# A change to a kernel

A Trainium2 kernel in raw Bass. Each change is traced through the code before it is run; then its result is given, and at the end why.

## The inputs

From the reference program:

~~~python
D_MODEL = 1024
BATCH = 1
SEQ = 256
DEPTH = 2
CHUNK = 64
Q_BLOCK = 128
P_DIM = 256
MLA_HEADS = 8
MLA_NOPE = 64
MLA_ROPE = 32
MLA_V = 64
Q_LORA = 256
KV_LORA = 256
ROPE_BASE = 10000.0
SB_HEADS = 8
SB_DIM = 64
FOX_HEADS = 16
FOX_DIM = 64
D_FF = ((-(-8 * D_MODEL // 3)) + 255) // 256 * 256
DEEPNORM_ALPHA = (2.0 * DEPTH) ** 0.25
DEEPNORM_BETA = (8.0 * DEPTH) ** -0.25
N_EVEN = (DEPTH + 1) // 2
N_ODD = DEPTH // 2
IN_A = Q_LORA + KV_LORA + MLA_ROPE
IN_B = 3 * SB_HEADS * SB_DIM
IN_C = 3 * FOX_HEADS * FOX_DIM + FOX_HEADS
MIX_A = MLA_HEADS * MLA_V + SB_HEADS * SB_DIM
MIX_C = FOX_HEADS * FOX_DIM
DEPTH_2 = 1
D_MIX = D_MODEL
RET_HEADS = 4
RET_DK = 128
RET_DV = 128
RET_CHUNK = 128
NSA_HEADS = 8
NSA_KV_GROUPS = 2
NSA_HPG = NSA_HEADS // NSA_KV_GROUPS
NSA_DH = 64
CMP_LEN = 32
CMP_STRIDE = 16
CMP_HID = 256
SEL_BLOCK = 64
SEL_TOPN = 16
WINDOW = 512
FORCED_SCORE = 1e9
ROPE_THETA = 10000.0
PEER_HEADS = 8
PEER_NKEYS = 128
PEER_TOPK = 16
PEER_DQ = 256
def setup_inputs(seed=0):
    out = dict(first_inputs(seed))
    for name, value in second_inputs(seed + 1).items():
        if name != "x":
            out[name + "_2"] = value
    return out
def setup_inputs(seed=0):
    import zlib
    import numpy as np
    out = dict(_drawn_inputs(seed))
    spreads = {}
    factors = {'a_q_norm': 8.0,
     'a_kv_norm': 8.0,
     'ple_b_gate': 8.0,
     'b_ada_2': 3.448,
     'g_norm_mix_2': 8.0,
     'pe_cmp_k_2': 8.0,
     'pe_cmp_v_2': 8.0,
     'w_cmp_k1_2': 3.569,
     'b_cmp_k1_2': 8.0,
     'w_cmp_k2_2': 3.546,
     'b_cmp_v1_2': 40.966,
     'g_norm_ffn_2': 7.647,
     'g_norm_final_2': 7.789}
    for name, (base, spread) in spreads.items():
        noise = np.random.default_rng([zlib.crc32(name.encode()), seed]).standard_normal(out[name].shape)
        drawn = base * np.exp(spread * noise) if base else spread * noise
        out[name] = __import__('jax').numpy.asarray(drawn.astype(out[name].dtype))
    for name, factor in factors.items():
        out[name] = (out[name] * factor).astype(out[name].dtype)
    return out
~~~

## The kernel

This version passes the check below. Parts that the changes do not touch are left out, as marked.

~~~python
from contextlib import ExitStack
import numpy as np
import concourse.bass as bass
from concourse import mybir
F32 = mybir.dt.float32
F32R = mybir.dt.float32r
U32 = mybir.dt.uint32
ALU = mybir.AluOpType
ACT = mybir.ActivationFunctionType
AX = mybir.AxisListType
ENG = mybir.EngineType
P = 128
S = 256
NT = S // P
D = 1024
KD = D // P
HALF = 512
# ... lines 18 to 20 left out
NH = 8
DH = 64
FOXH = 16
CHUNK = 64
NOPE, ROPE = 64, 32
QKD = NOPE + ROPE
# ... lines 27 to 40 left out
BIG = 1.0e30
TINY = float(np.finfo(np.float32).tiny)
KEEP = {}
# ... lines 44 to 60 left out
class Lane:
    def __init__(self, nc, engine, name):
        self.e, self.sem, self.n, self.seen = engine, nc.alloc_semaphore(f"{name}_done"), 0, {}
    def did(self, instruction):
        instruction.then_inc(self.sem, 1)
        self.n += 1
        return (self.sem, self.n)
    def wait(self, *results):
        for r in results:
            if r is None:
                continue
            sem, value = r
            if self.seen.get(id(sem), 0) < value:
                self.e.wait_ge(sem, value)
                self.seen[id(sem)] = value
def build(nc, a, out):
# ... lines 77 to 79 left out
    T, C, V, G = pe.e, act.e, dve.e, pool.e
    lanes = (pe, act, dve, pool)
    base = ExitStack()
    def barrier(who=lanes):
        for lane in who:
            lane.wait(*[(o.sem, o.n) for o in lanes if o.n], used_to_now())
    def release():
        barrier((act, dve, pool))
    def sb(stack, name, shape, dt=F32):
        return stack.enter_context(nc.sbuf_tensor(name, shape, dt))
    def load(engine, dst, src, name):
        sem = nc.alloc_semaphore(f"ld_{name}")
        engine.dma_start(dst, src).then_inc(sem, 16)
        return (sem, 16)
    bank = [base.enter_context(nc.psum_tensor(f"bank{i}", [P, HALF], F32))[:, :] for i in range(8)]
# ... lines 95 to 97 left out
    xh = sb(base, "xh", [P, KD, S], F32R)
    xl = sb(base, "xl", [P, KD, S], F32R)
# ... lines 100 to 105 left out
    ident = keep[:, slice(*KEEP["ident"])]
    iota = keep[:, slice(*KEEP["iota"])]
    ones = keep[:, slice(*KEEP["ones"])]
    def vcol(name, k=0, n=1):
        return vec[:, VEC[name][0] + k:VEC[name][0] + k + n]
# ... lines 111 to 161 left out
        T.matmul(o, left[0], right[0], start=start, stop=False, skip_group_check=True)
        T.matmul(o, left[0], right[1], start=False, stop=False, skip_group_check=True)
        return T.matmul(o, left[1], right[0], start=False, stop=stop, skip_group_check=True)
    operand = {"ready": []}
# ... lines 166 to 168 left out
    def project(left, nk, dst, width=HALF, need=None, hold=False):
        per = PIECE // width
        for k0 in range(0, nk, per):
            def products(h, l, k0=k0):
                for kk in range(min(per, nk - k0)):
                    k = k0 + kk
                    if left[0] is xh:
                        need_x(k)
                    if need:
                        need(k)
                    for t in range(NT):
                        ts = slice(t * P, (t + 1) * P)
                        last = mm3(dst[t], (left[0][:, k, ts], left[1][:, k, ts]),
                                   (h[:, kk * width:(kk + 1) * width], l[:, kk * width:(kk + 1) * width]),
                                   k == 0, k == nk - 1)
                return last
            done = step(products, hold=hold and k0 + per >= nk)
        return done
    def feature_piece(dst, low=V):
        def products(h, l):
            for k in range(KD):
                need_x(k)
                last = mm3(dst, (h[:, k * P:(k + 1) * P], l[:, k * P:(k + 1) * P]),
                           (xh[:, k, :], xl[:, k, :]), k == 0, k == KD - 1)
            return last
        return step(products, low)
    ada = {"next": None, "turn": 0, "every": 2}
    def ada_step():
        n = ada["next"]
        ada["turn"] += 1
        if n is None or n > 6 * KD or not ada["every"] or ada["turn"] % ada["every"]:
            return
        if n < 6 * KD:
            act.wait(ada["done"][n - 2] if n >= 2 else None)
            C.dma_start(ada["tile"][n % 2][:, :], a["w_ada"][n]).then_inc(ada["sem"][n % 2], 16)
        if n >= 1:
            m = n - 1
            t = ada["tile"][m % 2]
            dve.wait((ada["sem"][m % 2], 16 * (m // 2 + 1)), ada["cond"])
            ada["done"].append(dve.did(V.tensor_tensor_reduce(
                out=t[:, :], in0=t[:, :], in1=ada["silu_c"][:, :], scale=1.0, scalar=0.0,
                op0=ALU.mult, op1=ALU.add, accum_out=mod[:, m:m + 1])))
        ada["next"] = n + 1
# ... lines 212 to 232 left out
    def split_banks(banks, turned, gain=None, bias=None, tmp=None):
# ... lines 234 to 254 left out
                operand["ready"].append(dve.did(V.tensor_tensor(xl[:, 2 * i:2 * i + 2, :], src, xh[:, 2 * i:2 * i + 2, :],
                                                                ALU.subtract)))
# ... lines 257 to 261 left out
    def name(s):
        uid[0] += 1
        return f"{s}_{uid[0]}"
# ... lines 265 to 273 left out
    def layer_norm_into_x(z, st, stats_done, g, b, rows, scope):
# ... lines 275 to 286 left out
        normed = []
# ... lines 288 to 292 left out
        turned = turn_tokens(z, bank[4:8], normed)
        lo = split_banks(bank[4:8], turned, lambda k: vcol(g, k), lambda k: vcol(b, k), tmp)
        pool.wait(*normed)
        G.wait_ge(*lo)
        for t in range(NT):
            m = pool.did(G.tensor_tensor(x[:, t, :], z[:, t, :], rows[0], ALU.mult))
            pool.wait(m)
            xd = pool.did(G.tensor_tensor(x[:, t, :], x[:, t, :], rows[1], ALU.add))
        return lo, xd
    def rope(dst, src, cos, sin, h, d, scope_tiles, ready, free=None):
        ta, tb = scope_tiles
        hd = d // 2
        cb = cos.unsqueeze(1).broadcast_to([P, h, d])
        s1 = sin[:, 0:hd].unsqueeze(1).broadcast_to([P, h, hd])
        s2 = sin[:, hd:d].unsqueeze(1).broadcast_to([P, h, hd])
        tav = ta[:, 0:h * d].rearrange("p (h d) -> p h d", h=h)
        tbv = tb[:, 0:h * d].rearrange("p (h d) -> p h d", h=h)
        dve.wait(*ready, free)
        V.tensor_tensor(tav, src, cb, ALU.mult)
        V.tensor_tensor(tbv[:, :, 0:hd], src[:, :, hd:d], s1, ALU.mult)
        m = dve.did(V.tensor_tensor(tbv[:, :, hd:d], src[:, :, 0:hd], s2, ALU.mult))
        pool.wait(m)
        return pool.did(G.tensor_tensor(dst, tav, tbv, ALU.add)), m
    def values(o_banks, col, dv, w, v):
        T.matmul(o_banks[0][:, col:col + dv], w[:, 0:P], v[0], start=True, stop=True, skip_group_check=True)
        T.matmul(o_banks[1][:, col:col + dv], w[:, P:2 * P], v[0], start=True, stop=False, skip_group_check=True)
        return T.matmul(o_banks[1][:, col:col + dv], w[:, 2 * P:3 * P], v[1], start=False, stop=True,
                        skip_group_check=True)
    def head_region(b, h):
        return b[(h % 2) * DH:(h % 2 + 1) * DH, (h // 2 % 2) * S:(h // 2 % 2 + 1) * S]
    def values_T(o, w, v, first=True, last=True):
        T.matmul(o, v[0], w[:, 0:S], start=first, stop=False, skip_group_check=True)
        return T.matmul(o[:, P:S], v[1], w[:, S:384], start=False, stop=last, skip_group_check=True)
    def new_operand():
        operand["ready"] = [None] * (KD // 2)
    def deliver(j, b, done):
        src = b[:, :].rearrange("p (a t) -> p a t", a=2)
        act.wait(done)
        hi = act.did(C.activation(xh[:, 2 * j:2 * j + 2, :], src, ACT.Copy))
# ... lines 332 to 416 stand in the diff
        sc = [sb(scope, f"{n}_s{i}", [P, 384]) for i in range(2)]
        pr = [sb(scope, f"{n}_p{i}", [P, 384]) for i in range(3)]
        pt = [sb(scope, f"{n}_t{i}", [P, 384]) for i in range(2)]
        nm = sb(scope, f"{n}_m", [P, len(units), NT])
        sums = sb(scope, f"{n}_sum", [P, len(units), NT])
        rec = sb(scope, f"{n}_rec", [P, len(units), NT])
        expd, normed, turned, moved, valued = {}, {}, {}, {}, {}
        for st in range(len(units) + 3):
            u = st
            if u < len(units):
                _, q, k, v, gate, _, _, ready = units[u]
                b = scores[u % 2]
                pe.wait(masked.get(u - 2), *ready())
                T.matmul(b[:, 0:P], q[:, 0:P], k[:, 0:P], start=True, stop=True, skip_group_check=True)
                scored = pe.did(T.matmul(b[:, P:3 * P], q[:, P:2 * P], k, start=True, stop=True,
                                         skip_group_check=True))
                dve.wait(scored, expd.get(u - 2))
                masked[u] = dve.did(V.scalar_tensor_tensor(sc[u % 2][:, :], b[:, 0:384], scale, mask,
                                                           ALU.mult, ALU.add))
                V.wait_ge(*masked[u])
                V.tensor_reduce(nm[:, u, 0:1], sc[u % 2][:, 0:P], AX.X, ALU.max, negate=True)
                mx = dve.did(V.tensor_reduce(nm[:, u, 1:2], sc[u % 2][:, P:384], AX.X, ALU.max, negate=True))
                act.wait(mx, turned.get(u - 3))
# ... lines 440 to 444 left out
            if 0 <= u < len(units):
                gate = units[u][4]
                V.wait_ge(*expd[u])
# ... lines 448 to 453 left out
                pool.wait(m, expd[u])
# ... lines 455 to 459 left out
            if 0 <= u < len(units):
                b = turns[u % 2]
                pe.wait(*normed[u], moved.get(u - 2))
# ... lines 463 to 465 left out
                lane = dve if u % 2 else act
                lane.wait(turned[u], valued.get(u - 2))
                if u % 2:
                    moved[u] = dve.did(V.tensor_copy(pt[u % 2][:, :], b[:, 0:384]))
                else:
                    moved[u] = act.did(C.activation(pt[u % 2][:, :], b[:, 0:384], ACT.Copy))
# ... lines 472 to 481 stand in the diff
                if h % 4 == 3 and last_of_head:
                    taken[h // 4] = give(h // 4, b, closing(h // 4) if closing else valued[u])
            fill(st)
        return scope
    def pair_turn(dst, src, ready, banks, scale=1.0):
        done = {}
        for j in range(len(src) // 2):
            b = banks[j % len(banks)]
            pe.wait(*ready, done.get(j - len(banks)))
            for kk in range(2):
                for t in range(NT):
                    s = src[2 * j + kk](t)
                    last = T.transpose(b[0:s.shape[1], kk * S + t * P:kk * S + (t + 1) * P], s, ident)
            tr = pe.did(last)
            rows = s.shape[1]
            act.wait(tr)
            done[j] = act.did(C.activation(dst[0:rows, 2 * j:2 * j + 2, :],
                                           b[0:rows, :].rearrange("p (a t) -> p a t", a=2), ACT.Copy,
                                           scale=scale))
        return done[len(src) // 2 - 1]
    early = ExitStack()
    con = sb(early, "con", [P, EARLY["_size"]])
    def cst(nm_, lo=0, n=None):
        b0, e0 = EARLY[nm_]
        return con[:, b0 + lo:(e0 if n is None else b0 + lo + n)]
    layers = ExitStack()
    rows = sb(layers, "rows", [P, 5, D])
    ada["tile"] = [sb(layers, f"ada{i}", [P, D]) for i in range(2)]
    ada["sem"] = [nc.alloc_semaphore(f"ada_landed{i}") for i in range(2)]
    ada["silu_c"] = sb(layers, "silu_c", [P, D])
# ... lines 512 to 515 left out
    for j in range(KD // 2):
        js = slice(2 * j, 2 * j + 2)
        act.wait(ld_xt[j])
        hi = act.did(C.activation(xh[:, js, :], xt_f[:, js, :], ACT.Copy))
        dve.wait(hi)
        operand["ready"].append(dve.did(V.tensor_tensor(xl[:, js, :], xt_f[:, js, :], xh[:, js, :], ALU.subtract)))
# ... lines 522 to 525 left out
    def load_behind(used, dst, src, nm_):
        G.wait_ge(s_used, used)
        return load(G, dst, src, nm_)
    ld_con = load_behind(1, con[:, :], a["early"], "early")
    ld_x = load_behind(3, x[:, :, :], a["x_tm"], "x_tm")
    later = {}
    def mixer_a():
        scope = ExitStack()
        sbv = sb(scope, "sb_v", [P, NT, HALF])
        va = sb(scope, "va", [P, NT, HALF])
        qT = sb(scope, "qa_T", [P, NH, S])
# ... lines 537 to 697 stand in the diff
        qT = sb(scope, "foxq_T", [P, FOXH, S])
        kT = sb(scope, "foxk_T", [P, FOXH, S])
        vv = sb(scope, "fox_v", [P, NT, D])
        fz = sb(scope, "fox_f", [FOXH, S])
        fa = sb(scope, "fox_a", [FOXH, S])
# ... lines 703 to 712 left out
        ab = act.did(C.activation(fa[:, :], fz[:, :], ACT.Abs))
        C.wait_ge(*ab)
        ex = act.did(C.activation(fe[:, :], fa[:, :], ACT.Exp, scale=-1.0))
        C.wait_ge(*ex)
        ln = act.did(C.activation(fe[:, :], fe[:, :], ACT.Ln, bias=1.0))
        V.wait_ge(*ln)
# ... lines 719 to 722 left out
        cum = dve.did(V.tensor_scalar(fcum[:, :], fcum[:, :], -float(DH ** 0.5), None, ALU.mult))
        G.wait_ge(*cum)
# ... lines 725 to 728 left out
        mixed, masked, split_mix = {}, {}, {}
        def two_k(dst, j, left, need, hold=False):
# ... lines 731 to 741 left out
        def give(j, b, done):
            src = b[:, :].rearrange("p (a t) -> p a t", a=2)
            C.wait_ge(*done)
            hi = act.did(C.activation(mh[:, 2 * j:2 * j + 2, :], src, ACT.Copy))
            V.wait_ge(*hi)
            return dve.did(V.tensor_tensor(ml[:, 2 * j:2 * j + 2, :], src, mh[:, 2 * j:2 * j + 2, :], ALU.subtract))
        def v_piece(g, j):
            b = bank[6:8]
            if j == 0:
                pe.wait(copied.get("k"), copied.get("q"))
# ... lines 752 to 756 left out
        def head_piece(kind, m):
            b, dst = (bank[6], qT) if kind == "q" else (bank[7], kT)
            pe.wait(copied.get(kind), copied.get(("v", 0)), copied.get(("v", 1)))
# ... lines 760 to 764 left out
        def out_piece(g, j):
# ... lines 766 to 768 left out
            if j == 0 and g == 1:
                pe.wait(masked[FOXH - 2], masked[FOXH - 1])
# ... lines 771 to 776 left out
        def fill(st):
            if st % 2 and st < 17:
                ada_step()
            if st == 0:
                head_piece("q", 2)
                head_piece("k", 2)
            elif st < 3:
                head_piece("qk"[st - 1], 3)
            elif st < 7:
                v_piece(1, st - 3)
                if st == 6:
                    head_piece("q", 4)
            elif st < 13:
                if st == 7:
                    head_piece("k", 4)
                    head_piece("q", 5)
                else:
                    head_piece("kq"[st % 2], (st + 3) // 2)
            elif st < 16:
                out_piece(0, st - 13)
            else:
                out_piece(1, st - 16)
        units = [(h, qT[0:DH + 1, h, :], kT[0:DH + 1, h, :], [vv[:, s, h * DH:(h + 1) * DH] for s in range(2)],
                  None, True, True,
                  lambda h=h: (copied["q", h], copied["k", h], qone, ld_cum)) for h in range(FOXH)]
        inner = softmax_stream(units, cst("causal"), DH ** -0.5, bank[0:2], bank[2:4], bank[4:6], split_mix, give,
                               masked, fill)
# ... lines 804 to 861 left out
        sums = [bank[6], bank[7], bank[1], bank[4]]
# ... lines 863 to 892 left out
        done = []
# ... lines 894 to 916 left out
        scope = ExitStack()
        st = sb(scope, f"stats_mix{layer}", [P, NT, 2, 6])
# ... lines 919 to 930 left out
        lo, xd = layer_norm_into_x(z, st, sd, f"ln1_g{layer}", f"ln1_b{layer}", (rows[:, 0, :], rows[:, 1, :]), scope)
        scope.close()
        ada["every"] = 2
        scope = ExitStack()
        st = sb(scope, f"stats{layer}", [P, NT, 2, 6])
        ple_operand = ple_load(scope, layer)
        sd = ffn(z, st, scope, layer, xd)
        lo, xd = layer_norm_into_x(z, st, sd, f"ln2_g{layer}", f"ln2_b{layer}", (rows[:, 2, :], rows[:, 3, :]), scope)
# ... lines 939 to 950 left out
        done = ple(scope, layer, layer == 1, ple_operand, xd)
# ... lines 952 to 954 left out
    def rms_operand(scope, which, x_done, banks, sq=None):
# ... lines 956 to 972 left out
        normed = [act.did(C.activation(sq[:, 0, :], x[:, 0, :], ACT.Copy, scale=rr[:, 0:1])),
                  dve.did(V.tensor_scalar(sq[:, 1, :], x[:, 1, :], rr[:, 1:2], None, ALU.mult))]
        turned = turn_tokens(sq, banks, normed)
# ... lines 976 to 997 left out
    scope = ExitStack()
    ga1_row = sb(scope, "ga1", [P, D])
    row_diag = sb(scope, "row_diag", [P, KD, P])
    inner = ExitStack()
# ... lines 1002 to 1007 left out
    kdup = {n: sb(inner, f"kdup_{n}", [P, NT, 2, 2, DH]) for n in ("kc", "vc", "ks", "kw")}
# ... lines 1009 to 1015 left out
    kT = {n: sb(inner, f"kT_{n}", [P, 2, S]) for n in kdup}
# ... lines 1017 to 1047 left out
    zr = act.did(C.activation(zrow[:, :], vblk[0:1, 0, 0:2, :].rearrange("p a d -> p (a d)"), ACT.Copy))
    read, added, turned_in = {}, {}, {}
    def quarter(b, left, k0, need, hold=False):
# ... lines 1051 to 1080 left out
    def rotated_quarter(n, b, h, d, kind, y, r, free=None):
        rope_quarter(n, b, h, d, kind, y)
        pool.wait(free)
        added[n] = added["last"] = pool.did(G.tensor_tensor(rot[r][:, :, :].rearrange("p t c -> p (t c)"), rtab[0][:, :],
                                                            rtab[1][:, :], ALU.add))
    def turn_quarter(n, r, b, dst, free):
        pe.wait(added[n], free)
        for kk in range(2):
# ... lines 1089 to 1162 left out
        last = T.transpose(bank[5][:, S + t * 32:S + t * 32 + 3 * NH], gt_f[:, t * P:(t + 1) * P], ident[0:3 * NH, 0:3 * NH])
# ... lines 1164 to 1168 left out
    split_mix, masked, cmp_in, copied, decayed = {}, {}, {}, {}, {}
    def give(j, b, done):
        src = b[:, :].rearrange("p (a t) -> p a t", a=2)
        C.wait_ge(*done)
        hi = act.did(C.activation(mh[:, 2 * j:2 * j + 2, :], src, ACT.Copy))
        V.wait_ge(*hi)
        split_mix[j] = dve.did(V.tensor_tensor(ml[:, 2 * j:2 * j + 2, :], src, mh[:, 2 * j:2 * j + 2, :], ALU.subtract))
        return split_mix[j]
# ... lines 1177 to 1220 left out
    def cmp_keys(b):
        pe.wait(cmp_in["hid", "kc"], ld_cmp2)
# ... lines 1223 to 1271 left out
    def cmp_turn(b):
        pe.wait(cmp_in["weights"], cmp_in["scores"])
        for j in range(2):
            for t in range(NT):
                last = T.transpose(b[:, j * S + t * P:j * S + (t + 1) * P],
                                   pc_[:, t, 4 * j:4 * j + 4, :].rearrange("p h c -> p (h c)"), ident)
        p_ = pe.did(last)
# ... lines 1279 to 1285 stand in the diff
        pe.wait(cmp_in["turned"], cmp_in["v"])
        for pair_ in range(2):
            last = T.matmul(bank[4][:, pair_ * S:(pair_ + 1) * S], vblk[:, g, 2 * pair_:2 * pair_ + 2, :].rearrange("p h d -> p (h d)"),
                            pcT[:, g, :], start=False, stop=pair_ == 1, skip_group_check=True)
        return pe.did(last)
    def ret_scores(h, b, free):
        pe.wait(turned_in["rq0"], turned_in["rq1"], turned_in["rk0"], turned_in["rk1"] if h >= 2 else None, free)
        T.matmul(b[:, 0:S], rkT[:, h, 0:P], rqT[:, h, :], start=True, stop=True, skip_group_check=True)
        decayed["scores", h] = pe.did(T.matmul(b[:, S:384], rkT[:, h, P:S], rqT[:, h, P:S], start=True, stop=True,
                                               skip_group_check=True))
# ... lines 1296 to 1305 left out
    def ret_stats():
# ... lines 1307 to 1317 left out
        G.wait_ge(*e)
# ... lines 1319 to 1335 left out
        for kk in range(2):
# ... lines 1337 to 1345 left out
    def out_piece(g, half, free=None, hold=False):
        pe.wait(free)
        return quarter(outs_of[g], (mh, ml), 4 * half, lambda k: pe.wait(split_mix[k // 2]), hold)
# ... lines 1349 to 1432 left out
    units = []
    for h in range(NH):
        rows_ = slice((h % 2) * DH, (h % 2 + 1) * DH)
        for branch, kn, vt in ((1, "ks", nvs), (2, "kw", nvw)):
            units.append((h, nqT[rows_, h // 2, :], kT[kn][rows_, h // 4, :],
                          [vt[:, s_, (h // 4) * DH:(h // 4 + 1) * DH] for s_ in range(2)],
                          gt[:, :, branch * NH + h], branch == 1, branch == 2,
# ... lines 1440 to 1446 stand in the diff
    for g in range(4):
        if g == 3:
            out_piece(3, 0)
        y = out_piece(g, 1, hold=g == 3)
        gs = slice(g * QC, (g + 1) * QC)
# ... lines 1452 to 1456 left out
        xd = dve.did(V.tensor_tensor(x[:, :, gs], x[:, :, gs], resid[g % 2][:, :, :], ALU.add))
# ... lines 1458 to 1461 left out
    scope = ExitStack()
# ... lines 1463 to 1468 left out
    WA = sb(peer, "weighted", [P, NE, S])
# ... lines 1470 to 1493 left out
    moved, scored, copied = {}, {}, {}
    for st in range(2 * PH + 1):
        ph = st
        if ph < 2 * PH:
            b = bank[ph % 2]
            pe.wait(moved.get(ph - 2))
            if ph == 0:
                G.wait_ge(s_low, pos["q"] + AHEAD)
            y = feature_piece(b[:, 0:S], low=G)
            act.wait(y, scored.get(ph - 2))
# ... lines 1504 to 1507 left out
        pe.wait(moved[ph], ld_keys, copied.get(ph - 2))
# ... lines 1509 to 1512 left out
        scored[ph] = pe.did(last)
        act.wait(scored[ph], top.get(ph - 2))
# ... lines 1515 to 1530 left out
    def down(q, s, u, n, first=False):
# ... lines 1532 to 1553 left out
    TV = carve(NT, PH, TOPK)
# ... lines 1555 to 1580 left out
        s1 = dve.did(V.tensor_tensor(Wt[:, t, :, :], TV[:, t, :, :], TV[:, t, :, 0:1].broadcast_to([P, PH, TOPK]),
                                     ALU.subtract))
# ... lines 1583 to 1622 left out
    scope = ExitStack()
# ... lines 1624 to 1635 left out
    q1 = q0 + FIRST
# ... lines 1637 to 1661 left out
        lo = FIRST + g + 1
# ... lines 1663 to 1665 left out
        hi = FIRST + g + 1
        dst = WA[:, 0:hi, TB * g:TB * g + TB]
# ... lines 1668 to 1706 left out
    for lane in (act, dve):
        lane.wait((s_wc, ROUTES), (s_wm, ROUTES), (s_late, ROUTES - 1))
    route_scope.close()
    q1 = q1 + ROUTES
# ... lines 1711 to 1716 left out
    def weigh(q, s, u, n, first=False):
# ... lines 1718 to 1794 left out
    for t in range(NT):
        for g in range(2):
# ... lines 1797 to 1800 left out
            xd = dve.did(V.tensor_tensor(x[:, t, gs], x[:, t, gs], y[:, t, gs], ALU.add))
# ... lines 1802 to 1849 left out
def two_tiles(w):
    k, n = w.shape
    return w.reshape(k // 256, 2, P, n // HALF, HALF).transpose(3, 0, 2, 1, 4).reshape(-1, P, PIECE)
# ... lines 1853 to 1856 left out
def eight_tiles(w):
    w = np.pad(w, ((0, 0), (0, -w.shape[1] % P)))
    return w.reshape(KD, P, -1, P).transpose(2, 1, 0, 3).reshape(-1, P, PIECE)
def between(a, b):
    return np.stack([a, b], 1).reshape(-1, P, PIECE)
# ... lines 1862 to 1865 left out
    return [eight_tiles(w[:, 3 * D:]), v[0], *heads(0), *heads(1), *heads(2), *heads(3), v[1],
            *heads(4), *heads(5), *heads(6), *heads(7), w_out[[0, 1, 2, 4, 5, 6, 3, 7]]]
def layouts(i):
    g = {k: np.asarray(v) for k, v in i.items()}
    a_in, c_in, w2_in = g["a_w_in"][0], g["c_w_in"][0], g["w_in_2"][0]
# ... lines 1871 to 1876 stand in the diff
    kv = w2_in[:, 2560:3328].reshape(D, 6, P)
# ... lines 1878 to 1886 stand in the diff
           eight_tiles(w2_in[:, 3328:]), quarters(w2_in[:, 0:512]),
           four_tiles(g["w_cmp_v1_2"][0]), four_tiles(g["w_cmp_k1_2"][0]), quarters(w2_in[:, 512:2048]),
           quarters(g["w_out_2"][0])[[0, 2, 4, 1, 3, 5, 6, 7]],
           eight_tiles(g["w_peer_q_2"][0]), experts]
    stream = np.concatenate(seq)
# ... lines 1892 to 1904 left out
    k2, v2 = g["w_cmp_k2_2"][0], g["w_cmp_v2_2"][0]
# ... lines 1906 to 1927 left out
~~~

## The check

Each version is built for the chip and then run in the instruction-level simulator with its race detector on. The run must end, and the outputs must be finite and agree with the reference within bounds. A version can fail by a data race, a semaphore race, a deadlock, NaN or inf, wrong values, a read of memory that it has not written, or a refusal by the build. The simulator fills memory that was never written with NaN and refuses most reads of bytes that still belong to an earlier tile.

## Change 1, to the kernel above

~~~diff
--- before.py
+++ after.py
@@ -332,85 +332,6 @@
         dve.wait(hi)
         operand["ready"][j] = dve.did(V.tensor_tensor(xl[:, 2 * j:2 * j + 2, :], src, xh[:, 2 * j:2 * j + 2, :],
                                                       ALU.subtract))
-    def softmax_heads(units, mask, scale, base, ready, opened_by=None):
-        n = name("sm")
-        scope = ExitStack()
-        sc = [sb(scope, f"{n}_s{i}", [P, 384]) for i in range(3)]
-        pr = [sb(scope, f"{n}_p{i}", [P, 384]) for i in range(4)]
-        pt = [sb(scope, f"{n}_t{i}", [P, 384]) for i in range(2)]
-        nm = sb(scope, f"{n}_m", [P, len(units), NT])
-        sums = sb(scope, f"{n}_sum", [P, len(units), NT])
-        rec = sb(scope, f"{n}_rec", [P, len(units), NT])
-        masked, expd, normed, turned, moved, valued = {}, {}, {}, {}, {}, {}
-        pe.wait(*ready)
-        for st in range(len(units) + 4):
-            ada_step()
-            if st == 3 and opened_by:
-                opened_by()
-            u = st
-            if u < len(units):
-                _, q, k, v, extra, gate, _, _ = units[u]
-                b = bank[u % 3]
-                pe.wait(masked.get(u - 3))
-                ex = extra is not None
-                T.matmul(b[:, 0:P], q[:, 0:P], k[:, 0:P], start=True, stop=not ex, skip_group_check=True)
-                if ex:
-                    T.matmul(b[:, 0:P], extra[0], extra[1][:, 0:P], start=False, stop=True, skip_group_check=True)
-                last = T.matmul(b[:, P:3 * P], q[:, P:2 * P], k, start=not ex, stop=not ex, skip_group_check=True)
-                if ex:
-                    last = T.matmul(b[:, P:3 * P], extra[0], extra[1], start=False, stop=True, skip_group_check=True)
-                scored = pe.did(last)
-                dve.wait(scored, expd.get(u - 3))
-                masked[u] = dve.did(V.scalar_tensor_tensor(sc[u % 3][:, :], b[:, 0:384], scale, mask,
-                                                           ALU.mult, ALU.add))
-                dve.wait(masked[u])
-                V.tensor_reduce(nm[:, u, 0:1], sc[u % 3][:, 0:P], AX.X, ALU.max, negate=True)
-                mx = dve.did(V.tensor_reduce(nm[:, u, 1:2], sc[u % 3][:, P:384], AX.X, ALU.max, negate=True))
-                act.wait(mx, turned.get(u - 4))
-                C.activation(pr[u % 4][:, 0:P], sc[u % 3][:, 0:P], ACT.Exp, bias=nm[:, u, 0:1],
-                             accum_out=sums[:, u, 0:1])
-                expd[u] = act.did(C.activation(pr[u % 4][:, P:384], sc[u % 3][:, P:384], ACT.Exp,
-                                               bias=nm[:, u, 1:2], accum_out=sums[:, u, 1:2]))
-            u = st - 1
-            if 0 <= u < len(units):
-                gate = units[u][5]
-                dve.wait(expd[u])
-                m = dve.did(V.tensor_scalar(rec[:, u, :], sums[:, u, :], TINY, None, ALU.max))
-                dve.wait(m)
-                m = dve.did(V.reciprocal(rec[:, u, :], rec[:, u, :]))
-                if gate is not None:
-                    dve.wait(m)
-                    m = dve.did(V.tensor_tensor(rec[:, u, :], rec[:, u, :], gate, ALU.mult))
-                pool.wait(m, expd[u])
-                dve.wait(m)
-                normed[u] = [
-                    dve.did(V.tensor_scalar(pr[u % 4][:, 0:P], pr[u % 4][:, 0:P], rec[:, u, 0:1], None, ALU.mult)),
-                    pool.did(G.tensor_scalar(pr[u % 4][:, P:384], pr[u % 4][:, P:384], rec[:, u, 1:2], None, ALU.mult))]
-            u = st - 3
-            if 0 <= u < len(units):
-                b = bank[3 + u % 2]
-                pe.wait(*normed[u], moved.get(u - 2))
-                for c in range(3):
-                    last = T.transpose(b[:, c * P:(c + 1) * P], pr[u % 4][:, c * P:(c + 1) * P], ident)
-                turned[u] = pe.did(last)
-                lane = dve if u % 2 else act
-                lane.wait(turned[u], valued.get(u - 2))
-                if u % 2:
-                    moved[u] = dve.did(V.tensor_copy(pt[u % 2][:, :], b[:, 0:384]))
-                else:
-                    moved[u] = act.did(C.activation(pt[u % 2][:, :], b[:, 0:384], ACT.Copy))
-            u = st - 4
-            if 0 <= u < len(units):
-                h, _, _, v, _, _, first, last_of_head = units[u]
-                b = bank[5 + h // 4 % 2]
-                pe.wait(moved[u])
-                if h % 4 == 0 and first and h >= 8:
-                    pe.wait(operand["ready"][base // 2 + h // 4 - 2])
-                valued[u] = pe.did(values_T(head_region(b, h), pt[u % 2], v, first and not opened_by, last_of_head))
-                if h % 4 == 3 and last_of_head:
-                    deliver(base // 2 + h // 4, b, valued[u])
-        release()
-        scope.close()
     def softmax_stream(units, mask, scale, scores, turns, outs, taken, give, masked, fill, opened=None, closing=None):
         n = name("ss")
         scope = ExitStack()
@@ -472,10 +393,10 @@
             u = st - 3
             if 0 <= u < len(units):
                 h, _, _, v, _, first, last_of_head, _ = units[u]
-                b = outs[h // 4 % 2]
+                b = outs[h // 4 % len(outs)]
                 T.wait_ge(*moved[u])
                 if h % 4 == 0 and first:
-                    pe.wait(taken.get(h // 4 - 2))
+                    pe.wait(taken.get(h // 4 - len(outs)))
                     if opened:
                         opened(h // 4)
                 valued[u] = pe.did(values_T(head_region(b, h), pt[u % 2], v, first and not opened, last_of_head))
@@ -537,161 +458,198 @@
         kT = sb(scope, "ka_T", [P, NH, S])
         sqT = sb(scope, "sbq_T", [P, NH // 2, S])
         skT = sb(scope, "sbk_T", [P, NH // 2, S])
+        lz = sb(scope, "sb_l", [P, NH, 384])
+        az = [sb(scope, f"sb_a{i}", [P, 384]) for i in range(2)]
+        wz = [sb(scope, f"sb_w{i}", [P, 384]) for i in range(2)]
         heads_scope, scope = scope, ExitStack()
-        cT = sb(scope, "c_t", [P, 4, S])
         ch = sb(scope, "c_h", [P, 4, S], F32R)
         cl = sb(scope, "c_l", [P, 4, S], F32R)
         cn = sb(scope, "c_n", [P, NT, HALF])
         ss = sb(scope, "c_ss", [P, 2 * NT])
         sv = sb(scope, "c_sv", [P, 2 * NT])
         sr = sb(scope, "c_sr", [P, 2 * NT])
-        sbq = sb(scope, "sb_q", [P, NT, HALF])
-        sbk = sb(scope, "sb_k", [P, NT, HALF])
         qa = sb(scope, "qa", [P, NT, NH, QKD])
         ka = sb(scope, "ka", [P, NT, NH, QKD])
+        cT = qa[:, :, :, :].rearrange("p t h d -> p (t h d)")[:, 0:4 * S].rearrange("p (k t) -> p k t", k=4)
         kr_f = sb(scope, "kr_f", [ROPE, S])
         kr_t = sb(scope, "kr_t", [P, NT, ROPE])
         rt = [sb(scope, f"rope_a{i}", [P, HALF]) for i in range(2)]
+        moved, absd, ex = {}, {}, {}
+        def sb_piece(kind, m, b, free):
+            pe.wait(free)
+            y = feature_piece(bank[b][:, 0:S])
+            C.wait_ge(*y)
+            dst, scale = (sqT, DH ** -0.5) if kind == "q" else (skT, 1.0)
+            moved[kind, m] = act.did(C.activation(dst[:, m, :], bank[b][:, 0:S], ACT.Copy, scale=scale))
+        def sb_scores(h, b, stop):
+            rs = slice((h % 2) * DH, (h % 2) * DH + DH)
+            T.matmul(b[:, 0:S], skT[rs, h // 2, 0:P], sqT[rs, h // 2, :], start=True, stop=stop, skip_group_check=True)
+            return pe.did(T.matmul(b[:, S:384], skT[rs, h // 2, P:S], sqT[rs, h // 2, P:S], start=False, stop=stop,
+                                   skip_group_check=True))
+        def sb_first(h, b, free):
+            pe.wait(moved["q", h // 2], moved["k", h // 2], free)
+            zd = sb_scores(h, bank[b], True)
+            C.wait_ge(*zd)
+            absd[h] = act.did(C.activation(az[h % 2][:, :], bank[b][:, 0:384], ACT.Abs))
+            C.wait_ge(*absd[h])
+            ex[h] = act.did(C.activation(lz[:, h, :], az[h % 2][:, :], ACT.Exp, scale=-1.0))
         y = project((xh, xl), KD, bank[0:2])
         for lane in lanes:
             lane.wait(ld_keep, ld_con, ld_vec, half_set)
-        act.wait(y)
+        C.wait_ge(*y)
         for t in range(NT):
             for c in range(2):
                 sq = act.did(C.activation(cn[:, t, c * 256:(c + 1) * 256], bank[t][:, c * 256:(c + 1) * 256],
                                           ACT.Square, accum_out=ss[:, 2 * t + c:2 * t + c + 1]))
-        dve.wait(sq)
+        V.wait_ge(*sq)
         e = dve.did(V.tensor_scalar(sv[:, :], ss[:, :], 1.0 / 256, 1e-6, ALU.mult, ALU.add))
         r = rsqrt(sr[:, :], sv[:, :], e)
-        later["c"] = load_behind(8, ada["silu_c"][:, :], a["c"].broadcast_to([P, D]), "c")
-        later["rows"] = load_behind(12, rows[:, :, :], a["rows0"].unsqueeze(0).broadcast_to([P, 5, D]), "rows0")
-        dve.wait(r)
+        V.wait_ge(*r)
         normed = []
         for t in range(NT):
             normed.append(dve.did(V.tensor_tensor(
                 cn[:, t, :].rearrange("p (c n) -> p c n", c=2), bank[t][:, :].rearrange("p (c n) -> p c n", c=2),
                 sr[:, 2 * t:2 * t + 2].unsqueeze(2).broadcast_to([P, 2, 256]), ALU.mult)))
         kr = feature_piece(bank[2][:, 0:S])
-        act.wait(kr)
+        C.wait_ge(*kr)
         krc = act.did(C.activation(kr_f[:, :], bank[2][0:ROPE, 0:S], ACT.Copy))
-        for dst, b in ((sbq, bank[4:6]), (sbk, bank[6:8]), (sbv, bank[4:6])):
-            if dst is sbv:
-                pe.wait(q_out)
-            y = project((xh, xl), KD, b)
-            act.wait(y)
-            for t in range(NT):
-                c = act.did(C.activation(dst[:, t, :], b[t][:, :], ACT.Copy))
-            if dst is sbq:
-                q_out = c
-                turned = []
-                for j in range(2):
-                    pe.wait(*normed)
-                    for kk in range(2):
-                        for t in range(NT):
-                            k = 2 * j + kk
-                            last = T.transpose(bank[j][:, kk * S + t * P:kk * S + (t + 1) * P],
-                                               cn[:, t, k * P:(k + 1) * P], ident)
-                    turned.append(pe.did(last))
-                for k in range(4):
-                    dve.wait(turned[k // 2])
-                    g = dve.did(V.tensor_scalar(cT[:, k, :], bank[k // 2][:, (k % 2) * S:(k % 2 + 1) * S],
-                                                vcol("qkv_norm", k), None, ALU.mult))
-                act.wait(g)
-                h = act.did(C.activation(ch[:, :, :], cT[:, :, :], ACT.Copy))
-                dve.wait(h)
-                lo = dve.did(V.tensor_tensor(cl[:, :, :], cT[:, :, :], ch[:, :, :], ALU.subtract))
-        sb_done = c
+        sb_piece("q", 0, 5, None)
+        sb_piece("k", 0, 6, None)
+        turned = []
+        pe.wait(*normed)
+        for j in range(2):
+            for kk in range(2):
+                for t in range(NT):
+                    k = 2 * j + kk
+                    last = T.transpose(bank[3 + j][:, kk * S + t * P:kk * S + (t + 1) * P], cn[:, t, k * P:(k + 1) * P], ident)
+            turned.append(pe.did(last))
+        for k in range(4):
+            dve.wait(turned[k // 2])
+            g = dve.did(V.tensor_scalar(cT[:, k, :], bank[3 + k // 2][:, (k % 2) * S:(k % 2 + 1) * S],
+                                        vcol("qkv_norm", k), None, ALU.mult))
+        C.wait_ge(*g)
+        hi = act.did(C.activation(ch[:, :, :], cT, ACT.Copy))
+        V.wait_ge(*hi)
+        c_in = dve.did(V.tensor_tensor(cl[:, :, :], cT, ch[:, :, :], ALU.subtract))
         pe.wait(krc)
         for t in range(NT):
-            last = T.transpose(bank[3][:, t * ROPE:(t + 1) * ROPE], kr_f[:, t * P:(t + 1) * P], ident[0:ROPE, 0:ROPE])
+            last = T.transpose(bank[2][:, S + t * ROPE:S + (t + 1) * ROPE], kr_f[:, t * P:(t + 1) * P], ident[0:ROPE, 0:ROPE])
         tk = pe.did(last)
-        rd = None
-        for t in range(NT):
-            rd, _ = rope(kr_t[:, t:t + 1, :], bank[3][:, t * ROPE:(t + 1) * ROPE].rearrange("p (h d) -> p h d", h=1),
-                         cst("cos_a", t * ROPE, ROPE), cst("sin_a", t * ROPE, ROPE), 1, ROPE, rt, [tk], rd)
+        sb_piece("q", 1, 7, None)
+        rd, kr_read = None, None
+        for t in range(NT):
+            rd, kr_read = rope(kr_t[:, t:t + 1, :],
+                               bank[2][:, S + t * ROPE:S + (t + 1) * ROPE].rearrange("p (h d) -> p h d", h=1),
+                               cst("cos_a", t * ROPE, ROPE), cst("sin_a", t * ROPE, ROPE), 1, ROPE, rt, [tk], rd)
         pool.wait(rd)
         for t in range(NT):
             kc = pool.did(G.tensor_copy(ka[:, t, :, NOPE:QKD], kr_t[:, t:t + 1, :].broadcast_to([P, NH, ROPE])))
-        pe.wait(lo)
+        later["c"] = load_behind(8, ada["silu_c"][:, :], a["c"].broadcast_to([P, D]), "c")
+        sb_piece("k", 1, 5, moved["q", 0])
+        pe.wait(c_in)
         y = project((ch[:, 0:2, :], cl[:, 0:2, :]), 2, bank[0:2])
-        act.wait(y)
+        act.wait(y, c_in)
         for t in range(NT):
             qn = act.did(C.activation(qa[:, t, :, 0:NOPE], bank[t][:, :].rearrange("p (h d) -> p h d", h=NH), ACT.Copy))
-        pe.wait(sb_done)
-        y = project((ch[:, 0:2, :], cl[:, 0:2, :]), 2, [bank[4][:, 0:256], bank[5][:, 0:256]], 256)
-        for t in range(NT):
-            rd, _ = rope(qa[:, t, :, NOPE:QKD], bank[4 + t][:, 0:256].rearrange("p (h d) -> p h d", h=NH),
-                         cst("cos_a", t * ROPE, ROPE), cst("sin_a", t * ROPE, ROPE), NH, ROPE, rt, [y], rd)
-        pe.wait(sb_done, (act.sem, act.n))
-        y = project((ch[:, 2:4, :], cl[:, 2:4, :]), 2, bank[6:8])
-        act.wait(y)
-        for t in range(NT):
-            kn = act.did(C.activation(ka[:, t, :, 0:NOPE], bank[6 + t][:, :].rearrange("p (h d) -> p h d", h=NH), ACT.Copy))
-        pe.wait(qn)
-        y = project((ch[:, 2:4, :], cl[:, 2:4, :]), 2, bank[0:2])
-        act.wait(y)
-        for t in range(NT):
-            vn = act.did(C.activation(va[:, t, :], bank[t][:, :], ACT.Copy))
-        barrier()
-        q1 = pair_turn(qT, [lambda t, h=h: qa[:, t, h, :] for h in range(NH)], [], bank[0:2])
-        k1 = pair_turn(kT, [lambda t, h=h: ka[:, t, h, :] for h in range(NH)], [], bank[2:4])
-        q2 = pair_turn(sqT, [lambda t, m=m: sbq[:, t, m * P:(m + 1) * P] for m in range(4)], [], bank[4:6], DH ** -0.5)
-        k2 = pair_turn(skT, [lambda t, m=m: sbk[:, t, m * P:(m + 1) * P] for m in range(4)], [], bank[6:8])
-        barrier()
+        pe.wait(moved["k", 0], kr_read)
+        y = project((ch[:, 0:2, :], cl[:, 0:2, :]), 2, [bank[2][:, 0:256], bank[6][:, 0:256]], 256)
+        for t, b in ((0, 2), (1, 6)):
+            qr, q_read = rope(qa[:, t, :, NOPE:QKD], bank[b][:, 0:256].rearrange("p (h d) -> p h d", h=NH),
+                              cst("cos_a", t * ROPE, ROPE), cst("sin_a", t * ROPE, ROPE), NH, ROPE, rt, [y], kc if t == 0 else qr)
+        later["rows"] = load_behind(12, rows[:, :, :], a["rows0"].unsqueeze(0).broadcast_to([P, 5, D]), "rows0")
+        y = project((ch[:, 2:4, :], cl[:, 2:4, :]), 2, bank[3:5])
+        C.wait_ge(*y)
+        for t in range(NT):
+            kn = act.did(C.activation(ka[:, t, :, 0:NOPE], bank[3 + t][:, :].rearrange("p (h d) -> p h d", h=NH), ACT.Copy))
+        pe.wait(moved["q", 1], qn)
+        y = project((ch[:, 2:4, :], cl[:, 2:4, :]), 2, [bank[7][:, :], bank[0][:, :]])
+        C.wait_ge(*y)
+        for t, b in ((0, 7), (1, 0)):
+            vn = act.did(C.activation(va[:, t, :], bank[b][:, :], ACT.Copy))
+        sb_first(0, 5, moved["k", 1])
+        sb_piece("q", 2, 2, q_read)
+        sb_first(1, 1, qn)
+        sb_piece("k", 2, 6, q_read)
+        sb_first(2, 5, ex[0])
+        pe.wait(qr, qn)
+        q1 = pair_turn(qT[:, 0:4, :], [lambda t, h=h: qa[:, t, h, :] for h in range(0, 4)], [vn], [bank[7], bank[0]])
+        sb_piece("q", 3, 3, kn)
+        sb_first(3, 1, ex[1])
+        q2 = pair_turn(qT[:, 4:8, :], [lambda t, h=h: qa[:, t, h, :] for h in range(4, 8)], [q1], [bank[7], bank[0]])
+        sb_piece("k", 3, 4, kn)
+        sb_first(4, 5, ex[2])
+        pe.wait(kc, kn)
+        k1 = pair_turn(kT[:, 0:4, :], [lambda t, h=h: ka[:, t, h, :] for h in range(0, 4)], [q2], [bank[7], bank[0]])
+        sb_first(5, 1, ex[3])
+        pe.wait(moved["q", 2], moved["k", 2])
+        y = project((xh, xl), KD, [bank[2][:, :], bank[6][:, :]])
+        sb_first(6, 5, ex[4])
+        sb_first(7, 1, ex[5])
+        k2 = pair_turn(kT[:, 4:8, :], [lambda t, h=h: ka[:, t, h, :] for h in range(4, 8)], [k1], [bank[7], bank[0]])
+        C.wait_ge(*y)
+        for t, b in ((0, 2), (1, 6)):
+            sv_in = act.did(C.activation(sbv[:, t, :], bank[b][:, :], ACT.Copy))
+        for h0 in range(0, NH, 2):
+            act.wait(ex[h0 + 1])
+            ln = act.did(C.activation(lz[:, h0:h0 + 2, :], lz[:, h0:h0 + 2, :], ACT.Ln, bias=1.0))
+        release()
         scope.close()
-        scope = ExitStack()
         ada["next"] = 0
-        ada["every"] = 2
+        ada["every"] = 1
         act.wait(later["c"])
         ada["cond"] = act.did(C.activation(ada["silu_c"][:, :], ada["silu_c"][:, :], ACT.Silu))
         new_operand()
-        softmax_heads([(h, qT[0:QKD, h, :], kT[0:QKD, h, :], [va[:, s, h * DH:(h + 1) * DH] for s in range(2)],
-                        None, None, True, True) for h in range(NH)], cst("chunked"), QKD ** -0.5, 0, [q1, k1])
-        az = sb(scope, "sb_a", [P, NH, 384])
-        lz = sb(scope, "sb_l", [P, NH, 384])
-        wz = [sb(scope, f"sb_w{i}", [P, 384]) for i in range(2)]
-        spz, cum, left, valued, ex, ln = {}, {}, {}, {}, {}, {}
-        pe.wait((act.sem, act.n), (dve.sem, dve.n), (pool.sem, pool.n))
-        for h in range(NH):
-            b = bank[h]
-            rs = slice((h % 2) * DH, (h % 2) * DH + DH)
-            T.matmul(b[:, 0:S], skT[rs, h // 2, 0:P], sqT[rs, h // 2, :], start=True, stop=False,
-                     skip_group_check=True)
-            zd = pe.did(T.matmul(b[:, S:384], skT[rs, h // 2, P:S], sqT[rs, h // 2, P:S], start=False,
-                                 stop=False, skip_group_check=True))
-            act.wait(zd)
-            ab = act.did(C.activation(az[:, h, :], b[:, 0:384], ACT.Abs))
-            act.wait(ab)
-            ex[h] = act.did(C.activation(lz[:, h, :], az[:, h, :], ACT.Exp, scale=-1.0))
-        for h0 in range(0, NH, 2):
-            act.wait(ex[h0 + 1])
-            ln[h0] = ln[h0 + 1] = act.did(C.activation(lz[:, h0:h0 + 2, :], lz[:, h0:h0 + 2, :], ACT.Ln, bias=1.0))
-        for st in range(NH + 1):
-            h = st
-            if h < NH:
-                dve.wait(ln[h])
-                s1 = dve.did(V.scalar_tensor_tensor(az[:, h, :], bank[h][:, 0:384], 0.0, lz[:, h, :], ALU.max, ALU.add))
-                dve.wait(s1)
-                spz[h] = dve.did(V.tensor_tensor(lz[:, h, :], az[:, h, :], cst("past_neg"), ALU.mult))
-                b = bank[h]
-                pe.wait(spz[h])
-                T.matmul(b[:, 0:384], cst("suffix"), lz[:, h, :], start=False, stop=False, skip_group_check=True)
-                cum[h] = pe.did(T.matmul(b[:, P:S], ones, lz[:, h, S:384], start=False, stop=True,
-                                      skip_group_check=True))
-            h = st - 1
-            if h >= 0:
-                dve.wait(cum[h])
-                left[h] = dve.did(V.scalar_tensor_tensor(az[:, h, :], bank[h][:, 0:384], 0.0, cst("past_add"),
-                                                         ALU.min, ALU.add))
-                act.wait(left[h], valued.get(h - 2))
-                used = act.did(C.activation(wz[h % 2][:, :], az[:, h, :], ACT.Exp))
-                pe.wait(used)
-                valued[h] = pe.did(values_T(head_region(bank[h // 4 * 4], h), wz[h % 2],
-                                            [sbv[:, s, h * DH:(h + 1) * DH] for s in range(2)]))
-                if h % 4 == 3:
-                    deliver(2 + h // 4, bank[h // 4 * 4], valued[h])
+        mixed, masked, scored, spz, cum, left, weighed, valued = {}, {}, {}, {}, {}, {}, {}, {}
+        zb = [bank[5], bank[6]]
+        def give(j, b, done):
+            deliver(j, b, done)
+            return operand["ready"][j]
+        def sb_softplus(h):
+            V.wait_ge(*scored[h])
+            dve.wait(ln)
+            s1 = dve.did(V.scalar_tensor_tensor(lz[:, h, :], zb[h % 2][:, 0:384], 0.0, lz[:, h, :], ALU.max, ALU.add))
+            V.wait_ge(*s1)
+            spz[h] = dve.did(V.tensor_tensor(lz[:, h, :], lz[:, h, :], cst("past_neg"), ALU.mult))
+        def sb_sums(h):
+            b = zb[h % 2]
+            T.wait_ge(*spz[h])
+            T.matmul(b[:, 0:384], cst("suffix"), lz[:, h, :], start=False, stop=False, skip_group_check=True)
+            cum[h] = pe.did(T.matmul(b[:, P:S], ones, lz[:, h, S:384], start=False, stop=True, skip_group_check=True))
+        def sb_left(h):
+            V.wait_ge(*cum[h])
+            dve.wait(weighed.get(h - 2))
+            left[h] = dve.did(V.scalar_tensor_tensor(az[h % 2][:, :], zb[h % 2][:, 0:384], 0.0, cst("past_add"),
+                                                     ALU.min, ALU.add))
+            C.wait_ge(*left[h])
+            act.wait(valued.get(h - 2))
+            weighed[h] = act.did(C.activation(wz[h % 2][:, :], az[h % 2][:, :], ACT.Exp))
+        def sb_values(h):
+            T.wait_ge(*weighed[h])
+            if h % 4 == 0:
+                pe.wait(operand["ready"][2 + h // 4 - 1] if h else sv_in)
+            valued[h] = pe.did(values_T(head_region(bank[7], h), wz[h % 2],
+                                        [sbv[:, s, h * DH:(h + 1) * DH] for s in range(2)]))
+            if h % 4 == 3:
+                deliver(2 + h // 4, bank[7], valued[h])
+        def fill(st):
+            ada_step()
+            if st < NH:
+                pe.wait(left.get(st - 2))
+                scored[st] = sb_scores(st, zb[st % 2], False)
+            if 0 <= st - 1 < NH:
+                sb_sums(st - 1)
+            if 0 <= st - 2 < NH:
+                sb_values(st - 2)
+            if st < NH:
+                sb_softplus(st)
+            if 0 <= st - 1 < NH:
+                sb_left(st - 1)
+        units = [(h, qT[0:QKD, h, :], kT[0:QKD, h, :], [va[:, s, h * DH:(h + 1) * DH] for s in range(2)],
+                  None, True, True, lambda: (q2, k2)) for h in range(NH)]
+        pe.wait(vn, k2, sv_in)
+        inner = softmax_stream(units, cst("chunked"), QKD ** -0.5, bank[0:2], bank[2:4], [bank[4]], mixed, give, masked, fill)
         release()
-        scope.close()
+        inner.close()
         heads_scope.close()
     def mixer_c(z, st):
         scope = ExitStack()
@@ -1279,7 +1237,7 @@
         C.wait_ge(*p_)
         cmp_in["turned"] = act.did(C.activation(pcT[:, :, :], b[:, :].rearrange("p (a t) -> p a t", a=2), ACT.Copy))
     def opened(g):
-        pe.wait(split_mix.get(1 + g), zr)
+        pe.wait(zr)
         T.matmul(bank[4][:, :], zrow[:, :], xh[0:1, 0:2, :].rearrange("p a t -> p (a t)"), start=True, stop=False,
                  skip_group_check=True)
     def closing(g):
@@ -1440,7 +1398,7 @@
                           lambda: (turned_in["ks"], turned_in["kw"])))
     pe.wait(turned_in["nq0"], turned_in["nq1"], vs_in, vw_in, read["kw"], turned_in["vc"], turned_in["kc"])
     dve.wait(gd)
-    stream_scope = softmax_stream(units, cst("causal"), DH ** -0.5, bank[0:2], bank[2:4], [bank[4], bank[4]], {},
+    stream_scope = softmax_stream(units, cst("causal"), DH ** -0.5, bank[0:2], bank[2:4], [bank[4]], {},
                                   lambda g, b, done: give(2 + g, b, done), masked, fill, opened, closing)
     resid = [sb(stream_scope, f"gated_mix{i}", [P, NT, QC]) for i in range(2)]
     pe.wait(masked[14], masked[15])
@@ -1871,6 +1829,8 @@
     uq = g["a_w_uq"][0].reshape(256, NH, QKD)
     ukv = g["a_w_ukv"][0].reshape(256, NH, 128)
     uq_rope = np.pad(uq[:, :, NOPE:].reshape(2, P, 256).transpose(1, 0, 2).reshape(1, P, HALF), ((0, 0), (0, 0), (0, HALF)))
+    stick = [between(eight_tiles(a_in[:, 544 + m * P:544 + (m + 1) * P]), eight_tiles(a_in[:, 1056 + m * P:1056 + (m + 1) * P]))
+             for m in range(4)]
     def ffn(l):
         return [between(eight_tiles(g["ffn_w1"][l]), eight_tiles(g["ffn_w3"][l])), two_tiles(g["ffn_w2"][l]),
                 two_tiles(g["ple_w_gate"][l]), two_tiles(g["ple_w_proj"][l])]
@@ -1878,9 +1838,10 @@
     down = g["peer_down_2"][0].reshape(NE, NE, KD, P).transpose(1, 3, 2, 0).reshape(NE, P, PIECE)
     up = g["peer_up_2"][0].reshape(NE, NE, D).transpose(1, 0, 2)
     experts = np.concatenate([down[:LEAD], between(down[LEAD:], up[:NE - LEAD]), up[NE - LEAD:]])
-    seq = [two_tiles(a_in[:, :512]), eight_tiles(a_in[:, 512:544]), two_tiles(a_in[:, 544:]),
+    seq = [two_tiles(a_in[:, :512]), eight_tiles(a_in[:, 512:544]), *stick[0:2],
            two_tiles(uq[:, :, :NOPE].reshape(256, 512)), uq_rope,
            two_tiles(ukv[:, :, :NOPE].reshape(256, 512)), two_tiles(ukv[:, :, NOPE:].reshape(256, 512)),
+           *stick[2:4], two_tiles(a_in[:, 1568:]),
            two_tiles(g["a_w_out"][0]), *ffn(0),
            *fox(c_in, two_tiles(g["c_w_out"][0])), *ffn(1),
            quarters(w2_in[:, 2048:2560]), *[four_tiles(kv[:, pair].reshape(D, 256)) for pair in ([0, 2], [1, 3], [4, 5])],
~~~

### Trace

1. Hunks in diff order.
 - `softmax_heads` goes, with its closing `release()` and its per-stage `ada_step()`.
 - `softmax_stream`: the output bank index and the `taken` distance become `len(outs)`.
 - `mixer_a`: `sbq`/`sbk` go; stick-breaking q/k are made feature-major by `sb_piece` in banks 2 to 7; `cT` aliases `qa`; `lz`, `az`, `wz` move to the outer scope; stick-breaking heads run in `fill` on banks 5, 6, 7 beside softmax on banks 0 to 4.
 - `opened` loses `split_mix.get(1 + g)`; its caller passes `[bank[4]]`.
 - `layouts`: `stick` reorders the weight stream.

2. Stream order. Kernel consumption is 4 pieces (first 512 columns), kr, q0, k0, q1, k1, q-nope, q-rope, k-nope, v, then q2, k2, q3, k3, and 4 pieces of stick-breaking v. The host gives the 512-column block, kr, `*stick[0:2]`, uq, `uq_rope`, ukv twice, `*stick[2:4]`, `a_in[:, 1568:]`. IN_A = 544, so q is 544:1056, k 1056:1568, v from 1568. `between` of two (1,128,1024) arrays alternates q then k. The total stays at 12 pieces for the old 1536 columns, so later positions do not move.

3. Does a Pool wait on `s_used` block its own cause? `load_behind(8)` follows `kc` on Pool. Piece 8 is q1; nothing it needs follows that wait on Pool. `load_behind(12)` follows the second q rope; piece 12 is k-nope. The DVE rope waits before it (`kc`, `qr` of t=0) name Pool work issued before the wait. No cycle shows.

4. `cT` over `qa`: 4·256 = 1024 floats out of 2·8·96 = 1536. DVE writes it, ACT reads it for `ch`, DVE for `cl` (`c_in`). ACT overwrites with `qn` after `act.wait(y, c_in)`. The Pool `qr` write follows `pool.wait(m)`, where m is a DVE instruction counted after `c_in`. All three readers finish first.

5. Banks in the projection part.
 - Banks 0, 1: PE has waited `*normed` before the q-nope project.
 - Banks 3, 4: read by `g`, before `c_in`, which PE waited on before the k-nope project.
 - Bank 2: `krc` is waited on before the kr transposes into columns 256:320; q-rope waits `kr_read`.
 - Bank 6 waits `moved["k", 0]`; bank 5 for k1 waits `moved["q", 0]`.
 - Banks 7 and 0 for v wait `moved["q", 1], qn`.
 - q2 and k2 into 2 and 6 wait `q_read`, the last DVE read of both; q3 and k3 into 3 and 4 wait `kn`.
 - stick-breaking v into 2 and 6 waits `moved["q", 2], moved["k", 2]`.
 Every overwrite has its reader named or implied.

6. `sb_first`: h = 0, 2, 4, 6 use bank 5; 1, 3, 5, 7 use bank 1. Head 2 waits `ex[0]`, which follows `absd[0]`, so both bank 5 and `az[0]` are free; head 7 waits `ex[5]`. The second matmul has `start=False` on columns 256:384; the first one's start cleared the whole bank over all four quadrants, so it overwrites, as the Trainium skill states for a flagless write onto a clear bit. Heads 6 and 7 wait `moved` for m = 3, issued earlier.

7. `pair_turn` in halves: 4 heads give j = 0, 1 on banks 7 and 0. The first waits `vn` (last read of 7 and 0), the others chain `[q1]`, `[q2]`, `[k1]`. Their sources are covered by `pe.wait(qr, qn)` and `pe.wait(kc, kn)`.

8. Does closing `scope` free bytes in use? `release()` holds ACT, DVE and Pool on every lane including PE. The stream's new tiles are first written by those three, so PE needs no wait. `az`, `lz`, `wz` lie in `heads_scope`, still open.

9. Stream entry. Bank 1 was last read by `absd[7]`, and `k2` is a later ACT result; PE waits `vn, k2, sv_in`. Banks 2 and 6 are covered by `sv_in`, 5 by ACT order before it, 7 and 0 by `k2`, and 3 and 4 by earlier ACT work. Unit tuples have 8 entries in the order the stream unpacks.

10. `fill` by hand.
 - st=0: scores(0) in bank 5, softplus(0).
 - st=1: scores(1) in bank 6, sums(0) after `spz[0]`, softplus(1), left(0).
 - st=2: PE waits `left[0]`, rewrites bank 5; sums(1); values(0); softplus(2); left(1).
 - st=5: scores(5) wait `left[3]`; values(3), then `deliver(2, bank[7])`.
 - st=6: values(4) wait `ready[2]`.
 - st=9: values(7), `deliver(3)`.
 - st=10: nothing but `ada_step`. The range is 8+3 = 11, so all heads finish.
 `az[h%2]` waits `weighed[h-2]`; `wz[h%2]` waits `valued[h-2]`, set in the preceding part of the same or an earlier trip. `lz` is updated in place elementwise after `ln`.

11. One output bank: at h=4 PE waits `taken[0]`, which `give` returns as `operand["ready"][0]`: the DVE read, itself after the ACT read. Indices 0, 1 hold softmax heads and 2, 3 stick-breaking, matching the output weight's row order. `xh` is overwritten only after the release behind its last projection.

12. `ada["every"] = 1` gives 11 steps, n = 0..10. At n, `done` holds n-1 entries, so `done[n-2]` exists, and the tile's DMA wait 16·(m//2+1) counts one DMA per slot. The pace stays within the guard `n > 6 * KD`.

13. `opened` for g=0 loses the argument `split_mix.get(1)`. PE has by then passed `T.wait_ge(*moved[0])`; that result descends from `masked[0]` and DVE and ACT work of the stream, so any bank 4 read issued before the stream is finished. For g=1, `taken[0]` is `split_mix[2]`, the same wait as before. The fills of st 0 to 2 are left out.

14. What follows `mixer_a`: `release()` does not hold PE, so the last reads of bank 7 (`ready[3]`) and bank 4 (`ready[1]`) are unordered with PE until it waits them. Formerly bank 4 alone was in that state. The output projection's banks are in left-out lines. `need_x(0)` waits only `ready[0]`, so a first half placed in bank 4 or 7 would collide; no printed line shows such a placement.

15. Space. The outer scope gains 12288+3072+3072 = 18432 bytes and the projection scope loses 4096+8192 = 12288, so that peak grows 6144 to roughly 81 KB. The base total cannot be formed; `cT` was folded into `qa`, which limits the growth.

16. No printed line shows a failure. The riskiest new access is the `qn` write over `cT`, closed by `act.wait(y, c_in)`; the remaining doubts are the unseen output projection's banks and space. A pass is forecast.

Verdict before the run: it passes the check (chance of passing: 75 in 100).

### Result

The version passed the check. It also gave the right result on a Trainium2 chip.

## Why change 1 passed

A near version deadlocked:

~~~text
DeadlockException: Deadlock detected!
simulate(): machine quiescent with 12 timeline(s) still parked — deadlock:
  Core 0: PL waits for PE, PE waits for DVE, DVE waits for PL.
  The program has branches, so an instruction said to be still to come may never run.
  Core 0: PL is stuck at I-231 (DMACopy, kernel.py:92): piece_used (Sem109) is 10 and must be >= 12. PE I-471 (Matmult, kernel.py:164) would add 1, but comes 12 instructions after I-459, where PE is stuck; 320 more instructions would add to it.
[cut]
~~~

From that version to this one:

~~~diff
--- before.py
+++ after.py
@@ -505,6 +505,4 @@
         e = dve.did(V.tensor_scalar(sv[:, :], ss[:, :], 1.0 / 256, 1e-6, ALU.mult, ALU.add))
         r = rsqrt(sr[:, :], sv[:, :], e)
-        later["c"] = load_behind(8, ada["silu_c"][:, :], a["c"].broadcast_to([P, D]), "c")
-        later["rows"] = load_behind(12, rows[:, :, :], a["rows0"].unsqueeze(0).broadcast_to([P, 5, D]), "rows0")
         V.wait_ge(*r)
         normed = []
@@ -547,4 +545,5 @@
         for t in range(NT):
             kc = pool.did(G.tensor_copy(ka[:, t, :, NOPE:QKD], kr_t[:, t:t + 1, :].broadcast_to([P, NH, ROPE])))
+        later["c"] = load_behind(8, ada["silu_c"][:, :], a["c"].broadcast_to([P, D]), "c")
         sb_piece("k", 1, 5, moved["q", 0])
         pe.wait(c_in)
@@ -558,4 +557,5 @@
             qr, q_read = rope(qa[:, t, :, NOPE:QKD], bank[b][:, 0:256].rearrange("p (h d) -> p h d", h=NH),
                               cst("cos_a", t * ROPE, ROPE), cst("sin_a", t * ROPE, ROPE), NH, ROPE, rt, [y], kc if t == 0 else qr)
+        later["rows"] = load_behind(12, rows[:, :, :], a["rows0"].unsqueeze(0).broadcast_to([P, 5, D]), "rows0")
         y = project((ch[:, 2:4, :], cl[:, 2:4, :]), 2, bank[3:5])
         C.wait_ge(*y)
@@ -608,7 +608,7 @@
             V.wait_ge(*scored[h])
             dve.wait(ln)
-            s1 = dve.did(V.scalar_tensor_tensor(az[h % 2][:, :], zb[h % 2][:, 0:384], 0.0, lz[:, h, :], ALU.max, ALU.add))
+            s1 = dve.did(V.scalar_tensor_tensor(lz[:, h, :], zb[h % 2][:, 0:384], 0.0, lz[:, h, :], ALU.max, ALU.add))
             V.wait_ge(*s1)
-            spz[h] = dve.did(V.tensor_tensor(lz[:, h, :], az[h % 2][:, :], cst("past_neg"), ALU.mult))
+            spz[h] = dve.did(V.tensor_tensor(lz[:, h, :], lz[:, h, :], cst("past_neg"), ALU.mult))
         def sb_sums(h):
             b = zb[h % 2]
~~~

The easiest place to break was the Pool queue. `load_behind` runs `G.wait_ge(s_used, used)`, which holds every later Pool instruction. By the printed calls, pieces 1 to 4 are the first block, 5 kr, 6 to 9 q0, k0, q1, k1, 10 q-nope, 11 q-rope and 12 k-nope.

The near version put `load_behind(12, ...)` ahead of the kr rope's Pool adds. Its message shows the count at 10, needing 12. PE is stuck 12 instructions before the one that adds 1, the length of q-rope's product (2 k × 2 t × 3 matmuls). PE likely waits at `pe.wait(moved["k", 0], kr_read)`; `kr_read` comes from the second kr rope on DVE, which waits through `free` for the first rope's Pool add `rd`. That add lies behind Pool's wait for 12, so the circle closes.

Here the wait for 12 follows both q ropes, and the wait for 8 follows `kc`. Pieces 8 and 12 need no later Pool result in the printed lines. The rule, from the code and the message: an in-order queue must not wait for a count whose producer needs an instruction behind that wait.

The trace in hindsight. The forecast was right. Step 3 decided it: piece 8 as q1 and piece 12 as k-nope recount correctly, and the DVE rope waits named there (`kc`, `qr` of t=0) are Pool work issued ahead of the wait for 12. The message's 10, one piece short of q-rope, agrees with that numbering. No step's conclusion is proved false, but step 4 counts three readers of `cT` where the printed code has two: ACT for `ch` and DVE for `cl`.

Step 14 rested on left-out lines: `need_x(0)` "waits only `ready[0]`" is not printed, nor are the output projection's banks. The race check settles for the simulator that banks 4 and 7 meet no unordered write there, and the build settles the space doubt of step 15, whose net 6144 bytes recounts. The removed `split_mix` argument of step 13, with its fills left out, is settled likewise. The chip run gave the right result.

To carry over. When a DMA gated by a progress count sits on a compute queue, list the instructions behind the wait and check that the work raising the count needs none of them, directly or through another engine.
